# A change to a kernel

A Trainium2 kernel in raw Bass for eight cores. Each change is traced through the code before it is run; then its result is given, and at the end why.

## The inputs

From the reference program:

~~~python
D_MODEL = 1024
BATCH = 4
SEQ = 8192
DEPTH = 1
HEAD_DIM = 64
A_Q_HEADS = 8
A_KV_HEADS = 2
A_HALF_WINDOW = 128
B_HEADS = 8
B_PATTERNS = ((128, 1), (512, 4), (2048, 16))
D_FF = 2816
ROPE_THETA = 10000.0
NORM_EPS = 1e-6
FFN_RES_WEIGHT = 0.5
A_Q_W = A_Q_HEADS * HEAD_DIM
A_KV_W = A_KV_HEADS * HEAD_DIM
B_W = B_HEADS * HEAD_DIM
IN_W = A_Q_W + 2 * A_KV_W + 3 * B_W
MIX_W = A_Q_W + B_W
def setup_inputs(seed: int = 0) -> dict:
    key = jax.random.key(seed)
    ks = jax.random.split(key, 16)
    f32 = jnp.float32
    nrm = lambda k, shape, scale: jax.random.normal(k, shape, f32) * scale
    gain = lambda k: 1.0 + 0.02 * jax.random.normal(k, (DEPTH, D_MODEL), f32)
    x = jax.random.normal(ks[0], (BATCH, SEQ, D_MODEL), f32)
    offsets = jax.random.randint(ks[1], (BATCH, 1), 0, 4096, dtype=jnp.int32)
    positions = (jnp.arange(SEQ, dtype=jnp.int32)[None, :] + offsets).astype(jnp.int32)
    return {
        "x": x,
        "positions": positions,
        "norm_ffn1": gain(ks[2]),
        "w_gate1": nrm(ks[3], (DEPTH, D_MODEL, D_FF), D_MODEL ** -0.5),
        "w_up1": nrm(ks[4], (DEPTH, D_MODEL, D_FF), D_MODEL ** -0.5),
        "w_down1": nrm(ks[5], (DEPTH, D_FF, D_MODEL), D_FF ** -0.5),
        "norm_mix": gain(ks[6]),
        "w_in": nrm(ks[7], (DEPTH, D_MODEL, IN_W), D_MODEL ** -0.5),
        "a_sink": nrm(ks[8], (DEPTH, A_Q_HEADS), 0.5),
        "w_out": nrm(ks[9], (DEPTH, MIX_W, D_MODEL), MIX_W ** -0.5),
        "norm_ffn2": gain(ks[10]),
        "w_gate2": nrm(ks[11], (DEPTH, D_MODEL, D_FF), D_MODEL ** -0.5),
        "w_up2": nrm(ks[12], (DEPTH, D_MODEL, D_FF), D_MODEL ** -0.5),
        "w_down2": nrm(ks[13], (DEPTH, D_FF, D_MODEL), D_FF ** -0.5),
        "norm_final": 1.0 + 0.02 * jax.random.normal(ks[14], (D_MODEL,), f32),
    }
~~~

## The kernel

This version passes the check below. Parts that the changes do not touch are left out, as marked.

~~~python
import contextlib
import math
import numpy as np
import concourse.bass as bass
import concourse.mybir as mybir
from concourse.bass_utils import run_bass_kernel_spmd
F32 = mybir.dt.float32
BF16 = mybir.dt.bfloat16
I32 = mybir.dt.int32
ALU = mybir.AluOpType
AF = mybir.ActivationFunctionType
P = 128
DM = 1024
DFF = 2816
NFC = 22
# ... lines 16 to 19 left out
LOC = 5120
TT = 512
EPS = 1e-6
INW = 2304
# ... lines 24 to 54 left out
def piece(kind, k, q, col, n, kn, blk, outs):
    return dict(kind=kind, k=k, q=q, col=col, n=n, kn=kn, blk=blk, outs=outs)
def batches_b(hf):
# ... lines 58 to 60 left out
    def d1(jj, col, left, right, kn=P):
# ... lines 62 to 65 left out
        if left and right:
            dims = [[q_at(ma + 8) - q_at(ma), 2], [32, 16], [1, 8]]
        else:
            dims = [[32, 16], [1, 8]]
# ... lines 70 to 75 left out
        t0 = -64 + 128 * j if kn == P else 0
        return piece("d1", (t0 - kt0, 1), (q_at(ma) - q_at(qm0), dims), col, n, kn, jj, outs)
    def d4(b, jj, col, left, right, kn=P):
# ... lines 79 to 81 left out
        k0 = 4 * (-64 + 128 * j) + b if kn == P else b
        qd = [[512, 2], [1, P]] if left and right else [[1, P]]
        od = [[32, 2], [P, 4], [1, 32]] if left and right else [[P, 4], [1, 32]]
        return piece("d4", (k0 - kt0, 4), (tl * 512 + b * P, qd), col, n, kn, 17 + 5 * b + jj, [(col, [[1, n]], b, tl * 32, od)])
    def d16(a, b, which, col, kn=P):
        r = 4 * a + b
        m0 = {"L": (64, 192)[hf], "R": (-64, 64)[hf]}[which]
        t0 = 16 * m0 + r if kn == P else r
        blk = 37 + 2 * r + (1 if which == "L" else 0)
        return piece("d16", (t0 - kt0, 16), (b * P + a * 32, [[512, 4], [1, 32]]), col, P, kn, blk, [(col, [[1, P]], b, a * P, [[1, P]])])
    def batch(pieces, kn, masks):
        res.append(dict(pieces=pieces, kn=kn, n=sum(p["n"] for p in pieces), masks=masks))
    for g in range(4):
        ps = [d1(4 * g + i + 1, 256 * i, 1, 1) for i in range(4 if g < 3 else 3)]
        masks = [(0, "LR1", [[0, len(ps)], [1, 256]])]
        if g == 3:
            ps.append(d1(16, 768, 1, 0))
            if hf:
                ps.append(d1(0, 896, 0, 1))
                masks = [(0, "LR1", [[0, 4], [1, 256]])]
            else:
                masks.append((768, "LR1", [[1, P]]))
        batch(ps, P, masks)
    if hf == 0:
        batch([d1(0, 0, 0, 1, 64)] + [d4(b, 0, P + P * b, 0, 1, 64) for b in range(4)], 64,
              [(0, "H1", [[1, P]]), (P, "H4", [[0, 4], [1, P]])])
    for b in range(4):
        ps = [d4(b, jj, 256 * (jj - 1), 1, 1) for jj in (1, 2, 3)] + [d4(b, 4, 768, 1, 0)]
        if hf:
            batch(ps + [d4(b, 0, 896, 0, 1)], P, [(0, "LR4", [[0, 4], [1, 256]])])
        else:
            batch(ps, P, [(0, "LR4", [[0, 3], [1, 256]]), (768, "LR4", [[1, P]])])
    rs = [(a, b) for b in range(4) for a in range(4)]
    if hf:
        for g in range(4):
            ps = []
            for i, (a, b) in enumerate(rs[4 * g:4 * g + 4]):
                ps += [d16(a, b, "L", 256 * i), d16(a, b, "R", 256 * i + P)]
            batch(ps, P, [(0, "LR16", [[0, 4], [1, 256]])])
    else:
        for g in range(2):
            batch([d16(a, b, "L", P * i) for i, (a, b) in enumerate(rs[8 * g:8 * g + 8])], P, [(0, "LR16", [[0, 8], [1, P]])])
        for g in range(2):
            batch([d16(a, b, "R", P * i, 64) for i, (a, b) in enumerate(rs[8 * g:8 * g + 8])], 64, [(0, "H16", [[0, 8], [1, P]])])
    return res
def batches_a(T):
    def pc(j, col, lo, hi):
        ni = hi - lo + 1
# ... lines 130 to 145 stand in the diff
    MASK_AT[_name] = NMASK
    NMASK += _n
def attention_table():
    supers = [dict(kind="B", hf=0, c=h // 2, odd=h % 2, ld=h // 2) for h in range(8)]
    supers += [dict(kind="A", hf=hf, c=c, odd=o, ld=4 + c) for c in range(4) for o in range(2) for hf in range(2)]
    supers += [dict(kind="B", hf=1, c=h // 2, odd=h % 2, ld=8 + h // 2) for h in range(8)]
    batches = []
    ld_end = {}
    for si, su in enumerate(supers):
        su["i"] = si
        if su["kind"] == "B":
# ... lines 157 to 172 left out
        su["end"] = len(batches)
        ld_end[su["ld"]] = len(batches)
    return supers, batches, ld_end
def build_program():
    nc = bass.Bass("TRN2", target_bir_lowering=False)
    def din(name, shape, dt=F32):
        return nc.dram_tensor(name, shape, dt, kind="ExternalInput")
# ... lines 180 to 183 left out
    mask_d = din("masks", [P, NMASK])
# ... lines 185 to 195 left out
    out_d = nc.dram_tensor("out", [OWN, DM], F32, kind="ExternalOutput")
    x1_d = nc.dram_tensor("x1s", [LOC, DM], F32, kind="Internal")
    qk_d = nc.dram_tensor("qks", [NCH, P, LOC], BF16, kind="Internal")
    v_d = nc.dram_tensor("vs", [LOC, VROW], BF16, kind="Internal")
    cat_d = nc.dram_tensor("cats", [32, P, 8, P], BF16, kind="Internal")
    cs_d = nc.dram_tensor("ropes", [3, 32, LOC], F32, kind="Internal")
    rt_d = nc.dram_tensor("rope_tables", [2, P, LOC], F32, kind="Internal")
    rden_d = nc.dram_tensor("rdens", [32, 2048], F32, kind="Internal")
    winb_d = nc.dram_tensor("w_in_b", [DM, INW], BF16, kind="Internal")
    woutb_d = nc.dram_tensor("w_out_b", [DM, DM], BF16, kind="Internal")
    wg2b_d = nc.dram_tensor("w_gate2_b", [DM, DFF], BF16, kind="Internal")
    wu2b_d = nc.dram_tensor("w_up2_b", [DM, DFF], BF16, kind="Internal")
    wd2b_d = nc.dram_tensor("w_down2_b", [DFF, DM], BF16, kind="Internal")
    SUPERS, BATCHES, LD_END = attention_table()
    with contextlib.ExitStack() as stack:
# ... lines 211 to 215 left out
        def A32(off, dims, p0=0, n=P):
            return bass.AP(big32, p0 * ROW32 + off // 4, [[ROW32, n]] + [list(d) for d in dims])
        def A16(off, dims, p0=0, n=P):
            return bass.AP(big16, p0 * ROW16 + off // 2, [[ROW16, n]] + [list(d) for d in dims])
        def AI(off, dims, p0=0, n=P):
            return bass.AP(bigi, p0 * ROW32 + off // 4, [[ROW32, n]] + [list(d) for d in dims])
        def PS32(bank, dims, off=0, p0=0, n=P):
            return bass.AP(ps32, p0 * 4096 + bank * 512 + off, [[4096, n]] + [list(d) for d in dims])
        def PS16(bank, dims, off=0, p0=0, n=P):
            return bass.AP(ps16, p0 * 8192 + bank * 1024 + off, [[8192, n]] + [list(d) for d in dims])
        def DR(t, off, dims):
            return bass.AP(t, off, [list(d) for d in dims])
        def sem(name):
            return stack.enter_context(nc.semaphore(name))
# ... lines 230 to 236 left out
        def ffn_layout(tag, arena, wdr, gain_k, src_d, dst_d, n_tiles, final, weights=None):
# ... lines 238 to 251 left out
            F.junk = arena.get(DM * 2)
            F.gain = arena.get(DM * 4)
            F.fgain = arena.get(DM * 4) if final else None
            F.end = arena.off
# ... lines 256 to 286 left out
        def pool_ffn_weights(e, F):
            for g in range(4):
                for (w_d, o_w) in ((F.wdr[0], F.wg), (F.wdr[1], F.wu)):
                    e.dma_start(out=A16(o_w + g * 704 * 2, [[DFF, NDC], [1, 704]]),
                                in_=DR(w_d, g * 704, [[DFF, P], [P * DFF, NDC], [1, 704]])).then_inc(F.s_w[g], 16)
            e.wait_ge(r_st, 48)
            for hf in range(2):
                e.dma_start(out=A16(F.wd + hf * 11 * DM * 2, [[DM, 11], [1, DM]]),
                            in_=DR(F.wdr[2], hf * 11 * P * DM, [[DM, P], [P * DM, 11], [1, DM]])).then_inc(F.s_wd, 16)
        def ffn_transposes(e, F, k):
# ... lines 297 to 299 left out
            for dc in range(NDC):
                ins = e.transpose(out=PS16(7, [[1, P]], off=dc * P), in_=A16(F.h[k % 2] + dc * P * 2, [[1, P]]),
                                  identity=ident)
            ins.then_inc(F.s_tr, 1)
        def ffn_stats(e, F, k):
# ... lines 305 to 308 left out
            e.activation(out=A16(F.h[k % 2], [[1, DM]]), in_=A32(F.xn[k % 2], [[1, DM]]), func=AF.Square, scale=1.0 / 32.0,
                         accum_out=ss).then_inc(F.s_sq, 1)
            e.wait_ge(F.s_sq, k + 1)
            e.activation(out=ss, in_=ss, func=AF.Sqrt, bias=EPS, scale=1.0).then_inc(F.s_rt, 1)
# ... lines 313 to 326 left out
        def ffn_load_gain(e, F):
            e.dma_start(out=A32(F.gain, [[1, DM]]), in_=DR(gains_d, F.gk * DM, [[0, P], [1, DM]])).then_inc(F.s_gain, 16)
            if F.final:
                e.dma_start(out=A32(F.fgain, [[1, DM]]), in_=DR(gains_d, 3 * DM, [[0, P], [1, DM]])).then_inc(F.s_gain, 16)
        def ffn_load_xn(e, F, k):
# ... lines 332 to 335 left out
            e.dma_start(out=A32(F.xn[k % 2], [[1, DM]]),
                        in_=DR(F.src, k * P * DM, [[DM, P], [1, DM]])).then_inc(F.s_xn[k % 2], 16)
        def pe_ffn(e, F, tail=None):
            for i in range(F.n):
                hT = F.hT[i % 2]
                e.wait_ge(F.s_hT, 4 * i + 4)
                for f in range(NFC):
# ... lines 343 to 348 left out
                    for dc in range(NDC):
                        ins = e.matmul(out=PS32(f % 2, [[1, TT]]), lhsT=A16(F.wg + (dc * DFF + f * P) * 2, [[1, P]]),
                                       rhs=A16(hT + dc * TT * 2, [[1, TT]]), start=(dc == 0), stop=(dc == NDC - 1))
                    ins.then_inc(F.s_g, 1)
                    if n >= 2:
                        e.wait_ge(F.s_a, n - 1)
                    for dc in range(NDC):
                        ins = e.matmul(out=PS32(2 + f % 2, [[1, TT]]), lhsT=A16(F.wu + (dc * DFF + f * P) * 2, [[1, P]]),
                                       rhs=A16(hT + dc * TT * 2, [[1, TT]]), start=(dc == 0), stop=(dc == NDC - 1))
                    ins.then_inc(F.s_u, 1)
# ... lines 359 to 364 left out
                for s in range(4):
                    for hf in range(2):
# ... lines 367 to 369 left out
                        for f in range(NFC):
                            ins = e.matmul(out=PS32(4 + m % 3, [[1, 512]]),
# ... lines 372 to 374 left out
                        ins.then_inc(F.s_d, 1)
                    if tail is not None and i == F.n - 1:
                        tail(s)
        def act_ffn(e, F):
            for i in range(F.n):
                for f in range(NFC):
# ... lines 381 to 384 left out
                    e.activation(out=A32(F.sg, [[1, TT]]), in_=PS32(f % 2, [[1, TT]]), func=AF.Silu).then_inc(F.s_sg, 1)
# ... lines 386 to 391 left out
                if F.final:
                    for s in range(4):
# ... lines 394 to 396 left out
                        e.activation(out=A16(F.junk, [[1, DM]]), in_=A32(F.xr[k % 2], [[1, DM]]), func=AF.Square,
                                     scale=1.0 / 32.0, accum_out=ss).then_inc(F.s_fsq, 1)
                        e.wait_ge(F.s_fsq, k + 1)
                        e.activation(out=ss, in_=ss, func=AF.Sqrt, bias=EPS, scale=1.0).then_inc(F.s_frt, 1)
        def dve_ffn(e, F, tail=None):
            for i in range(F.n):
                for f in range(NFC):
# ... lines 404 to 406 left out
                    e.tensor_tensor(out=A16(F.act + f * TT * 2, [[1, TT]]), in0=A32(F.sg, [[1, TT]]),
                                    in1=PS32(2 + f % 2, [[1, TT]]), op=ALU.mult).then_inc(F.s_a, 1)
# ... lines 409 to 411 left out
                for s in range(4):
# ... lines 413 to 415 left out
                    for hf in range(2):
                        m = 2 * k + hf
                        e.wait_ge(F.s_d, m + 1)
                        xh = A32(xr + hf * 2048, [[1, 512]])
# ... lines 420 to 443 left out
        def sp_ffn(e, F, tail=None, third=None):
            for i in range(F.n):
# ... lines 446 to 449 left out
                for s in range(4):
# ... lines 451 to 455 left out
                    e.dma_start(out=A32(F.xr[k % 2], [[1, DM]]),
                                in_=DR(F.src, k * P * DM, [[DM, P], [1, DM]])).then_inc(F.s_xr[k % 2], 16)
# ... lines 458 to 466 left out
        def dve_rope(e):
            cnt = [0]
            def step(ins):
                cnt[0] += 1
                ins.then_inc(r_ang, 1)
# ... lines 472 to 497 left out
        def act_rope(e):
            fl = lambda o: A32(o, [[1, RN]])
            e.wait_ge(r_ang, 9)
            e.activation(out=fl(R_SIN), in_=fl(R_U), func=AF.Sin, bias=0.0, scale=1.0).then_inc(r_sin, 1)
            e.activation(out=fl(R_NSIN), in_=fl(R_U), func=AF.Sin, bias=0.0, scale=-1.0).then_inc(r_sin, 1)
            e.wait_ge(r_ang, 16)
            e.activation(out=fl(R_COS), in_=fl(R_U), func=AF.Sin, bias=math.pi / 2, scale=1.0).then_inc(r_sin, 1)
# ... lines 505 to 507 left out
        def sp_rope_out(e):
            for i, (o, need) in enumerate(((R_COS, 3), (R_NSIN, 2), (R_SIN, 2))):
                e.wait_ge(r_sin, need)
                e.dma_start(out=DR(cs_d, i * 32 * LOC, [[RN, 4], [LOC, 32], [1, RN]]), in_=A32(o, [[1, RN]])).then_inc(r_st, 16)
        r_rep = sem("rope_spread")
        def sp_rope_spread(e):
            e.wait_ge(r_st, 48)
            for q in range(8):
                j, f = q // 2 % 2, q % 2
                for i, row in ((0, 16 * j), (1, (2 - f) * 32 + 16 * j)):
                    e.dma_start(out=DR(rt_d, (i * P + 16 * q) * LOC, [[LOC, 16], [1, LOC]]),
                                in_=DR(cs_d, row * LOC, [[LOC, 16], [1, LOC]])).then_inc(r_rep, 16)
# ... lines 520 to 527 left out
        pc = Arena(F1.end)
# ... lines 529 to 536 left out
        def pool_casts(e):
            def load(p):
                w, wb, cols, dc, c0, wd, g, s = PIECES[p]
                e.dma_start(out=A32(o_pcf, [[1, wd]]), in_=DR(w, dc * P * cols + c0, [[cols, P], [1, wd]])).then_inc(c_ld, 16)
            def during(i):
# ... lines 542 to 546 left out
                for j in range(NSLOT):
                    n = NSLOT * (i - 1) + j
                    e.wait_ge(F1.s_a, i * NFC + 2 * j + 1)
                    if n < len(PIECES):
# ... lines 551 to 559 left out
                        e.dma_start(out=DR(wb, dc * P * cols + c0, [[cols, P], [1, wd]]), in_=A16(o_pcb, [[1, wd]])).then_inc(s, 16)
                        if n + 1 < len(PIECES):
                            load(n + 1)
                    if n % 3 == 2:
                        w, wb, r, s = CASTS[n // 3]
                        e.dma_start(out=DR(wb, r * P * DM, [[DM, P], [1, DM]]),
                                    in_=DR(w, r * P * DM, [[DM, P], [1, DM]])).then_inc(s, 16)
# ... lines 567 to 625 left out
        def pe_p_transposes(e, k):
# ... lines 627 to 629 left out
            for dc in range(NDC):
                ins = e.transpose(out=PS16(7, [[1, P]], off=dc * P), in_=A16(o_hb[k % 2] + dc * P * 2, [[1, P]]),
                                  identity=ident)
            ins.then_inc(p_tr, 1)
        def pe_proj(e):
            e.wait_ge(p_win, 32)
            for T in range(NT1):
                hT = o_hT2[T % 2]
                e.wait_ge(p_hT, 4 * T + 4)
                for i, ch in enumerate(CHUNKS[T]):
# ... lines 640 to 642 left out
                    for dc in range(NDC):
                        ins = e.matmul(out=PS32(n % 4, [[1, TT]]), lhsT=A16(o_win + (dc * INW + ch * P) * 2, [[1, P]]),
                                       rhs=A16(hT + dc * TT * 2, [[1, TT]]), start=(dc == 0), stop=(dc == NDC - 1))
                    ins.then_inc(p_mm, 1)
                    if i in tr_at(T):
                        pe_p_transposes(e, 4 * (T + 1) + tr_at(T)[i])
                    if i in v_at(T):
# ... lines 650 to 653 left out
                        for dc in range(NDC):
                            ins = e.matmul(out=PS32(4 + v % 2, [[1, 512]]), lhsT=A16(hT + (dc * TT + s * P) * 2, [[1, P]]),
                                           rhs=A16(o_win + (dc * INW + NCH * P) * 2, [[1, 512]]),
                                           start=(dc == 0), stop=(dc == NDC - 1))
                        ins.then_inc(p_vm, 1)
                        if v < NVA:
                            if v:
                                e.wait_ge(p_va, v)
                            for dc in range(NDC):
                                ins = e.matmul(out=PS32(6, [[1, P]]), lhsT=A16(hT + (dc * TT + s * P) * 2, [[1, P]]),
                                               rhs=A16(o_win + (dc * INW + NCH * P + 512) * 2, [[1, P]]),
                                               start=(dc == 0), stop=(dc == NDC - 1))
                            ins.then_inc(p_vam, 1)
        def act_proj(e):
            def stats(k):
# ... lines 669 to 672 left out
                e.activation(out=A16(o_hb[k % 2], [[1, DM]]), in_=A32(o_xa[k % 4], [[1, DM]]), func=AF.Square,
                             scale=1.0 / 32.0, accum_out=ss).then_inc(p_sq, 1)
                e.wait_ge(p_sq, k + 1)
                e.activation(out=ss, in_=ss, func=AF.Sqrt, bias=EPS, scale=1.0).then_inc(p_rt, 1)
            def norm(k):
                e.wait_ge(p_rc, k + 1)
                e.activation(out=A16(o_hb[k % 2], [[1, DM]]), in_=A32(o_xa[k % 4], [[1, DM]]), func=AF.Copy,
                             scale=A32(o_small + 4 * (64 + k), [[1, 1]])).then_inc(p_h, 1)
# ... lines 681 to 693 left out
            for hf in range(2):
                e.dma_start(out=A16(o_win + hf * 4 * INW * 2, [[INW, 4], [1, INW]]),
                            in_=DR(winb_d, hf * 4 * P * INW, [[INW, P], [P * INW, 4], [1, INW]])).then_inc(p_win, 16)
            e.wait_ge(r_rep, 16 * 16)
            for i, o in enumerate((o_cosT, o_sinT)):
                e.dma_start(out=A32(o, [[1, 2 * TT]]), in_=DR(rt_d, i * P * LOC, [[LOC, P], [1, 2 * TT]])).then_inc(p_tab, 16)
# ... lines 700 to 704 left out
            for i, o in enumerate((o_cosT, o_sinT)):
                e.dma_start(out=A32(o + 2 * TT * 4, [[1, LOC - 2 * TT]]),
                            in_=DR(rt_d, i * P * LOC + 2 * TT, [[LOC, P], [1, LOC - 2 * TT]])).then_inc(p_tab2, 16)
            for T in range(NT1):
                for i in range(len(CHUNKS[T])):
                    if i in tr_at(T):
                        ready(4 * (T + 1) + tr_at(T)[i])
                    if i in v_at(T):
# ... lines 713 to 719 left out
                        e.copy(out=A16(row, [[65, 8], [1, 64]]), in_=PS32(4 + v % 2, [[64, 8], [1, 64]])).then_inc(p_v, 1)
                        if v < NVA:
                            e.wait_ge(p_vam, v + 1)
                            e.copy(out=A16(row + VW * 2, [[65, 2], [1, 64]]), in_=PS32(6, [[64, 2], [1, 64]])).then_inc(p_va, 1)
# ... lines 724 to 732 left out
        def dve_proj(e):
            dve_p_recip(e, 5)
            e.wait_ge(p_tab, 32)
            for T in range(NT1):
                if T == 2:
                    e.wait_ge(p_tab2, 32)
                for i, ch in enumerate(CHUNKS[T]):
# ... lines 740 to 747 left out
                    e.tensor_tensor(out=A32(o_tR[n % 2], [[1, TT]]), in0=PS32(n % 4, [[1, TT]]),
                                    in1=A32(o_sinT + T * TT * 4, [[1, TT]]), op=ALU.mult).then_inc(p_raw, 1)
                    e.tensor_tensor(out=A32(o_tC[n % NR], [[1, TT]]), in0=PS32(n % 4, [[1, TT]]),
# ... lines 751 to 753 left out
        def pool_proj(e):
            seq = [(T, ch) for T in range(NT1) for ch in CHUNKS[T]]
            e.wait_ge(p_mm, 1)
            for sl in range(NV):
                e.memset(A16(o_vrow[sl] + 64 * 2, [[65, 10], [1, 1]]), 1.0).then_inc(p_one, 1)
# ... lines 759 to 779 left out
        def sp_xa(e, k):
# ... lines 781 to 784 left out
            e.dma_start(out=A32(o_xa[k % 4], [[1, DM]]),
                        in_=DR(x1_d, k * P * DM, [[DM, P], [1, DM]])).then_inc(p_xa[k % 4], 16)
# ... lines 787 to 790 left out
        def sp_proj(e):
            seq = [(T, ch) for T in range(NT1) for ch in CHUNKS[T]]
            def store(n):
                T, ch = seq[n]
                e.wait_ge(p_add, n + 1)
                e.dma_start(out=DR(qk_d, ch * P * LOC + T * TT, [[LOC, P], [1, TT]]),
# ... lines 797 to 801 left out
            for T in range(NT1):
                for i in range(len(CHUNKS[T])):
# ... lines 804 to 810 left out
                    if i in v_at(T):
# ... lines 812 to 816 left out
                        e.dma_start(out=DR(v_d, v * P * VROW, [[VROW, P], [1, w]]),
                                    in_=A16(o_vrow[v % NV], [[1, w]])).then_inc(p_st[v % NV], 16)
            store(NCHK - 1)
        def proj_done(e):
            for sl in range(NV):
                e.wait_ge(p_st[sl], 16 * len(range(sl, NSUB1, NV)))
            for sl in range(NG):
                e.wait_ge(p_qs[sl], 16 * len(range(sl, NCHK, NG)))
# ... lines 825 to 844 left out
        assert aa.off >= F1.end
# ... lines 846 to 856 left out
        a_sink_s = sem("a_sink")
        a_es = sem("a_exp_sink")
        a_ld = [sem("a_qk_load%d" % i) for i in range(2)]
        a_lkA = sem("a_kA_load")
        a_lv1 = sem("a_vB_d1")
# ... lines 862 to 867 stand in the diff
        a_O = sem("a_pv")
        a_ev = [sem("a_out_copied%d" % b) for b in range(4)]
        ACT_BANKS = (1, 3)
        DVE_BANKS = (0, 2)
        a_rdl = sem("a_den_load")
# ... lines 873 to 877 left out
        NSUP = len(SUPERS)
        NBAT = len(BATCHES)
        LDS = [("B", 0, c) for c in range(4)] + [("A", 0, c) for c in range(4)] + [("B", 1, c) for c in range(4)]
# ... lines 881 to 883 left out
        def load_qk(e, ld):
            kind, hf, c = LDS[ld]
            sl = ld % 2
            ch = c if kind == "A" else 5 + c
            q0, nq = (0, OWN) if kind == "A" else (2048 * hf, 2048)
            e.dma_start(out=A16(o_QE[sl], [[1, nq]], p0=0, n=64),
                        in_=DR(qk_d, ch * P * LOC + q0, [[LOC, 64], [1, nq]])).then_inc(a_ld[sl], 16)
            e.dma_start(out=A16(o_QO[sl], [[1, nq]], p0=64, n=64),
                        in_=DR(qk_d, (ch * P + 64) * LOC + q0, [[LOC, 64], [1, nq]])).then_inc(a_ld[sl], 16)
            if kind == "B":
                k0, nk = (1024, 4096) if hf else (0, 3072)
                e.dma_start(out=A16(o_K[sl], [[1, nk]]),
                            in_=DR(qk_d, (9 + c) * P * LOC + k0, [[LOC, P], [1, nk]])).then_inc(a_ld[sl], 16)
        def vblocks(e, blk, nblk, blk_step, tok, tok_step, blk_tok, s, n=P):
            e.dma_start(out=A16(v_at_block(blk), [[blk_step * VW, nblk], [1, VW]], n=n),
                        in_=DR(v_d, tok * VROW, [[tok_step * VROW, n], [blk_tok * VROW, nblk], [1, VW]])).then_inc(s, 16)
# ... lines 900 to 927 stand in the diff
                su = bt["su"]
                sl = su["ld"] % 2
                if i == 0 or BATCHES[i - 1]["su"]["ld"] != su["ld"]:
                    e.wait_ge(a_ld[sl], LD_CNT[su["ld"]])
                    if su["kind"] == "A":
# ... lines 933 to 935 left out
                qb = o_QO[sl] if su["odd"] else o_QE[sl]
                kb = o_kA if su["kind"] == "A" else o_K[sl]
                for p in bt["pieces"]:
                    ins = e.matmul(out=PS32(2 * (i % 2), [[1, p["n"]]], off=p["col"], n=p["kn"]),
                                   lhsT=A16(kb + p["k"][0] * 2, [[p["k"][1], p["kn"]]]),
                                   rhs=A16(qb + p["q"][0] * 2, p["q"][1]), start=True, stop=True, skip_group_check=True)
                ins.then_inc(a_S, 1)
            def values(i):
                bt = BATCHES[i]
                su = bt["su"]
                isB = su["kind"] == "B"
# ... lines 947 to 955 stand in the diff
                for p, (col, cdims, bank, off, dims) in outs:
                    b = bank if isB else bt["tl"]
                    fresh = bt["first"] and b not in touched
                    if fresh:
                        touched.add(b)
                        if su["i"]:
                            e.wait_ge(a_ev[b], su["i"])
                    lhsT = (A16(v_at_block(p["blk"]) + h * 130, [[1, 65]], n=p["kn"]) if isB else
                            A16(o_vA + (p["blk"] * 130 + su["odd"] * 65) * 2, [[1, 65]], n=p["kn"]))
                    ins = e.matmul(out=PS32(4 + b, dims, off=off, n=65), lhsT=lhsT,
                                   rhs=A16(o_pT[i % NPT] + col * 2, cdims, n=p["kn"]),
                                   start=fresh, stop=False, skip_group_check=True)
                ins.then_inc(a_O, 1)
# ... lines 969 to 980 left out
        def copy_out(e, bt, b):
            su = bt["su"]
            out = A32(o_HB[su["i"] % NHB] + b * 2048, [[1, 512]], n=65)
            src = PS32(4 + b, [[1, 512]], n=65)
            if su["kind"] == "B":
                return e.copy(out=out, in_=src) if b in ACT_BANKS else e.tensor_copy(out, src)
            es = A32(o_es + 4 * (su["c"] + 4 * su["odd"]), [[1, 1]], n=65)
            if b in ACT_BANKS:
                return e.activation(out=out, in_=src, func=AF.Identity, bias=es, scale=1.0)
            return e.tensor_scalar(out=out, in0=src, scalar1=es, scalar2=None, op0=ALU.add)
        def act_attn(e):
            def evac(i):
# ... lines 993 to 995 left out
                if set(bt["ends"]) & set(ACT_BANKS):
                    e.wait_ge(a_O, i + 1)
# ... lines 998 to 1002 left out
            for i, bt in enumerate(BATCHES):
                e.wait_ge(a_S, i + 1)
                if i >= NPT:
                    e.wait_ge(a_O, i - NPT + 1)
                e.activation(out=A16(o_pT[i % NPT], [[1, bt["n"]]], n=bt["kn"]),
                             in_=PS32(2 * (i % 2), [[1, bt["n"]]], n=bt["kn"]), func=AF.Exp, scale=0.125).then_inc(a_E, 1)
# ... lines 1009 to 1019 left out
        def dve_attn(e):
            def evac(i):
# ... lines 1022 to 1024 left out
                if set(bt["ends"]) & set(DVE_BANKS):
                    e.wait_ge(a_O, i + 1)
# ... lines 1027 to 1031 left out
            def normalize(s):
                su = SUPERS[s]
# ... lines 1034 to 1036 left out
                if su["kind"] == "B":
                    dims, out = [[1, 2048]], [[1, 2048]]
                else:
                    dims, out = [[512, 4], [32, 16], [1, 32]], [[32, 4], [P, 16], [1, 32]]
                e.tensor_tensor(out=A16(o_CT[s % 2], out, n=64), in0=A32(o_HB[s % NHB], dims, n=64),
                                in1=A32(o_RB[s % 2], dims, n=64), op=ALU.mult).then_inc(a_cm, 1)
# ... lines 1043 to 1049 left out
            for su in SUPERS:
                due[su["end"] + 5] = su["i"]
                late[su["end"] + 12] = su["i"]
            for i in range(NBAT + 13):
                if i < NBAT:
                    bt = BATCHES[i]
# ... lines 1056 to 1062 stand in the diff
                if 1 <= i <= NBAT and BATCHES[i - 1]["ends"]:
                    if BATCHES[i - 1]["su"]["i"] == 8 and BATCHES[i - 1]["tl"] == 0:
                        e.wait_ge(a_es, 1)
                    evac(i - 1)
                if i in due:
                    recip(due[i])
                if i in late:
# ... lines 1070 to 1075 stand in the diff
                            in_=A16(o_CT[s % 2], [[P, 16], [1, P]], n=64)).then_inc(a_cs[s % 2], 16)
        def sp_attn_first(e):
            for sl in range(NV):
                e.wait_ge(p_st[sl], 16 * len(range(sl, 17, NV)))
            load_v(e, 0, ("d1",))
            for sl in range(NG):
                e.wait_ge(p_qs[sl], 16 * len(range(sl, CHUNK0[5] + 10, NG)))
            for sl in range(2):
                e.wait_ge(F1.s_st[sl], 16 * 2 * F1.n)
            e.wait_ge(a_zq, 2)
            load_qk(e, 0)
        def sp_attn(e):
# ... lines 1088 to 1090 left out
            load_v(e, 0, ("d4", "d16"))
            e.wait_ge(a_zq, 4)
            load_qk(e, 1)
            e.dma_start(out=A16(o_kA, [[1, 33 * P]]), in_=DR(qk_d, 4 * P * LOC, [[LOC, P], [1, 33 * P]])).then_inc(a_lkA, 16)
            e.dma_start(out=A16(o_vA, [[130, 33], [1, 130]]),
                        in_=DR(v_d, VW, [[VROW, P], [P * VROW, 33], [1, 130]])).then_inc(a_lvA, 16)
            for s, su in enumerate(SUPERS):
# ... lines 1098 to 1101 left out
                if su["end"] == LD_END[su["ld"]] and su["ld"] + 2 < len(LDS):
                    e.wait_ge(a_O, su["end"])
                    load_qk(e, su["ld"] + 2)
                e.wait_ge(a_rd, s + 1)
                e.dma_start(out=DR(rden_d, s * 2048, [[16, P], [1, 16]]), in_=A32(o_RD[s % 2], [[1, 16]])).then_inc(a_rst, 16)
                e.wait_ge(a_rst, 16 * (s + 1))
                if s >= 2:
# ... lines 1109 to 1116 stand in the diff
                                in_=DR(woutb_d, 0, [[DM, P], [P * DM, NDC], [1, DM]])).then_inc(o_wo_s, 16)
        def attn_done(e):
            for sl in range(2):
                e.wait_ge(a_cs[sl], 16 * (NSUP // 2))
        ar = Arena(F1.wg)
        g_wg = ar.get(NDC * DFF * 2)
        g_act = ar.get(NFC * TT * 2)
        g_sg = ar.get(TT * 4)
        assert ar.off <= o_wo
        ar = Arena(o_wo + NDC * DM * 2)
        g_wu = ar.get(NDC * DFF * 2)
        g_wd = ar.get(NFC * DM * 2)
        g_hT = ar.get(NDC * TT * 2)
        g_xn = [ar.get(DM * 4) for _ in range(2)]
        g_xr = [ar.get(DM * 4) for _ in range(2)]
# ... lines 1132 to 1138 stand in the diff
        o_r = sem("o_resid")
        o_st = [sem("o_store%d" % i) for i in range(2)]
        g_s_w = [sem("g_gate_up_w%d" % g) for g in range(4)]
        g_s_wd = sem("g_down_w")
        g_s_gain = sem("g_final_gain")
        g_s_sq = sem("g_sumsq")
        g_s_rt = sem("g_root")
        g_s_rc = sem("g_recip")
        g_s_h = sem("g_h")
# ... lines 1148 to 1158 left out
        g_s_frc = sem("g_fin_recip")
        g_s_fo = sem("g_fin_out")
        g_s_st = [sem("g_store%d" % i) for i in range(2)]
        def rows(t_d, k):
            hf, b, a = k // 16, k // 4 % 4, k % 4
# ... lines 1164 to 1176 stand in the diff
                e.wait_ge(g_s_h, k + 1)
                if k:
                    e.wait_ge(g_s_hT, k)
                for dc in range(NDC):
                    ins = e.transpose(out=PS16(7, [[1, P]], off=dc * P), in_=A16(g_h + dc * P * 2, [[1, P]]), identity=ident)
                ins.then_inc(g_s_tr, 1)
# ... lines 1183 to 1188 left out
            for i in range(NT2):
                e.wait_ge(g_s_hT, 4 * i + 4)
                e.wait_ge(o_r, 8 * (i + 1))
                for f in range(NFC):
# ... lines 1193 to 1198 left out
                    for dc in range(NDC):
                        ins = e.matmul(out=PS32(f % 2, [[1, TT]]), lhsT=A16(g_wg + (dc * DFF + f * P) * 2, [[1, P]]),
                                       rhs=A16(g_hT + dc * TT * 2, [[1, TT]]), start=(dc == 0), stop=(dc == NDC - 1))
                    ins.then_inc(g_s_g, 1)
                    if n >= 2:
                        e.wait_ge(g_s_a, n - 1)
                    for dc in range(NDC):
                        ins = e.matmul(out=PS32(2 + f % 2, [[1, TT]]), lhsT=A16(g_wu + (dc * DFF + f * P) * 2, [[1, P]]),
                                       rhs=A16(g_hT + dc * TT * 2, [[1, TT]]), start=(dc == 0), stop=(dc == NDC - 1))
                    ins.then_inc(g_s_u, 1)
# ... lines 1209 to 1211 left out
                for s in range(4):
# ... lines 1213 to 1216 left out
                    for hf in range(2):
# ... lines 1218 to 1220 left out
                        for f in range(NFC):
                            ins = e.matmul(out=PS32(4 + m % 3, [[1, 512]]), lhsT=A16(g_act + (f * TT + s * P) * 2, [[1, P]]),
                                           rhs=A16(g_wd + (f * DM + hf * 512) * 2, [[1, 512]]), start=(f == 0), stop=(f == NFC - 1))
                        ins.then_inc(g_s_d, 1)
                if i + 1 < NT2:
                    transposes(4 * (i + 1) + 3)
        def act_last(e):
            junk = A16(g_sg, [[1, DM]])
# ... lines 1229 to 1235 stand in the diff
            def norm(k):
# ... lines 1237 to 1243 stand in the diff
                e.copy(out=A16(g_hT + (k % 4) * P * 2, [[TT, NDC], [1, P]]),
                       in_=PS16(7, [[P, NDC], [1, P]])).then_inc(g_s_hT, 1)
            e.wait_ge(c_gu, 16 * 64)
            gate_up_weights(e, 0)
            for s in range(4):
# ... lines 1249 to 1253 left out
            for i in range(NT2):
                for f in range(NFC):
# ... lines 1256 to 1259 left out
                    e.activation(out=A32(g_sg, [[1, TT]]), in_=PS32(f % 2, [[1, TT]]), func=AF.Silu).then_inc(g_s_sg, 1)
                e.wait_ge(g_s_a, (i + 1) * NFC)
                for s in range(4):
# ... lines 1263 to 1270 left out
                    e.activation(out=junk, in_=A32(g_xr[k % 2], [[1, DM]]), func=AF.Square, scale=1.0 / 32.0,
                                 accum_out=ss).then_inc(g_s_fsq, 1)
                    e.wait_ge(g_s_fsq, k + 1)
                    e.activation(out=ss, in_=ss, func=AF.Sqrt, bias=EPS, scale=1.0).then_inc(g_s_frt, 1)
                if i + 1 < NT2:
# ... lines 1276 to 1293 stand in the diff
                    e.wait_ge(g_s_sg, n + 1)
                    e.wait_ge(g_s_u, n + 1)
                    e.tensor_tensor(out=A16(g_act + f * TT * 2, [[1, TT]]), in0=A32(g_sg, [[1, TT]]),
                                    in1=PS32(2 + f % 2, [[1, TT]]), op=ALU.mult).then_inc(g_s_a, 1)
                for s in range(4):
# ... lines 1299 to 1303 left out
                    for hf in range(2):
                        m = 2 * k + hf
                        e.wait_ge(g_s_d, m + 1)
                        xh = A32(xr + hf * 2048, [[1, 512]])
                        e.scalar_tensor_tensor(out=xh, in0=PS32(4 + m % 3, [[1, 512]]), scalar=0.5, in1=xh,
                                               op0=ALU.mult, op1=ALU.add).then_inc(g_s_r, 1)
                    ss = A32(o_small + 4 * (128 + k), [[1, 1]])
                    xa = A32(xr, [[1, DM]])
# ... lines 1312 to 1323 stand in the diff
                if k + 4 < NSUB2:
                    store_x(k + 4)
                e.wait_ge(g_s_fo, k + 1)
                e.dma_start(out=rows(out_d, k), in_=A32(g_xr[k % 2], [[1, DM]])).then_inc(g_s_st[k % 2], 16)
        def gate_up_weights(e, g):
            for (w_d, o_w) in ((wg2b_d, g_wg), (wu2b_d, g_wu)):
                e.dma_start(out=A16(o_w + g * 704 * 2, [[DFF, NDC], [1, 704]]),
# ... lines 1331 to 1356 stand in the diff
            e.dma_start(out=A32(g_fgain, [[1, DM]]), in_=DR(gains_d, 3 * DM, [[0, P], [1, DM]])).then_inc(g_s_gain, 16)
            e.wait_ge(c_wd2, 16 * 22)
            for hf in range(2):
                e.dma_start(out=A16(g_wd + hf * 11 * DM * 2, [[DM, 11], [1, DM]]),
                            in_=DR(wd2b_d, hf * 11 * P * DM, [[DM, P], [P * DM, 11], [1, DM]])).then_inc(g_s_wd, 16)
            for i in range(NT2):
# ... lines 1363 to 1365 left out
                if more:
                    load_cat(4 * i + 4)
                    load_x(4 * i + 4)
                    load_x(4 * i + 5)
                for s in range(4):
                    if more and s < 3:
                        load_cat(4 * i + 5 + s)
                    if more and s < 2:
                        load_x(4 * i + 6 + s)
# ... lines 1375 to 1418 left out
        def _(e):
# ... lines 1420 to 1430 left out
            for sl in range(2):
                e.wait_ge(g_s_st[sl], 16 * (NSUB2 // 2))
    return nc
def _masks():
# ... lines 1435 to 1443 left out
        return (c[None, :] <= k).astype(np.float32)
    def H(c):
        m = np.zeros((P, P), np.float32)
        m[0:64] = R(c)[64:128]
        return m
# ... lines 1449 to 1455 stand in the diff
    cols = []
    for c in range(4):
        cols += [c * 64 + d, (c + 4) * 64 + d]
    cols += [512 + d, 576 + d]
    cols += [768 + h * 64 + d for h in range(8)]
# ... lines 1461 to 1463 left out
def _w_out_order():
    rows = []
    for c in range(4):
        rows += [np.arange(c * 64, c * 64 + 64), np.arange((c + 4) * 64, (c + 4) * 64 + 64)]
    return np.concatenate(rows + [np.arange(512, 1024)])
# ... lines 1469 to 1473 left out
def make_in_maps(inputs):
# ... lines 1475 to 1481 left out
    masks = _masks()
    common = {
        "invf": invf, "ident": ident, "masks": masks, "gains": np.ascontiguousarray(gains),
# ... lines 1485 to 1496 left out
    for c in range(8):
        b, hf = c // 2, c % 2
# ... lines 1499 to 1504 left out
        m = dict(common)
# ... lines 1506 to 1515 left out
        b, hf = c // 2, c % 2
# ... lines 1517 to 1522 left out
~~~

## The check

Each version is built for the chip and then run in the instruction-level simulator with its race detector on. The run must end, and the outputs must be finite and agree with the reference within bounds. A version can fail by a data race, a semaphore race, a deadlock, NaN or inf, wrong values, a read of memory that it has not written, or a refusal by the build. The simulator fills memory that was never written with NaN and refuses most reads of bytes that still belong to an earlier tile.

## Change 1, to the kernel above

~~~diff
--- before.py
+++ after.py
@@ -130,16 +130,16 @@
         return piece("a", (P * (4 * T + j), 1), (T * 512 + 8 * lo, [[8, ni], [32, 16], [1, 8]]), col, P * ni, P, 4 * T + j,
                      [(col, [[1, P * ni]], 0, 8 * lo, [[8, ni], [32, 16], [1, 8]])])
     if T:
-        one = [pc(1, 0, 0, 2), pc(-1, 384, 0, 0), pc(2, 512, 1, 3), pc(4, 896, 3, 3)]
-        name = "A0"
+        one = [pc(-1, 0, 0, 0), pc(1, 128, 0, 2), pc(2, 512, 1, 3), pc(4, 896, 3, 3)]
+        m1 = (0, "A0", [[384, 3], [1, 256]])
     else:
         one = [pc(1, 0, 0, 2), pc(4, 384, 3, 3), pc(2, 512, 1, 3)]
-        name = "A1"
+        m1 = (0, "A1", [[1, 896]])
     two = [pc(0, 0, 0, 1), pc(3, 256, 2, 3)]
     n1 = sum(p["n"] for p in one)
-    return [dict(pieces=one, kn=P, n=n1, masks=[(0, name, [[1, n1]])]),
-            dict(pieces=two, kn=P, n=512, masks=[(0, "A2", [[1, 512]])])]
-MASKS = (("LR1", 256), ("LR4", 256), ("LR16", 256), ("H1", 128), ("H4", 128), ("H16", 128), ("A0", 1024), ("A1", 896), ("A2", 512))
+    return [dict(pieces=one, kn=P, n=n1, masks=[m1]),
+            dict(pieces=two, kn=P, n=512, masks=[(128, "A2", [[1, 256]])])]
+MASKS = (("LR1", 256), ("LR4", 256), ("LR16", 256), ("H1", 128), ("H4", 128), ("H16", 128), ("A0", 1024), ("A1", 896), ("A2", 256))
 MASK_AT = {}
 NMASK = 0
 for _name, _n in MASKS:
@@ -862,6 +862,9 @@
         a_lv4 = sem("a_vB_d4")
         a_lv16 = sem("a_vB_d16")
         a_lvA = sem("a_vA_load")
+        a_lw1 = sem("a_vB_d1_second")
+        a_lw4 = sem("a_vB_d4_second")
+        a_lw16 = sem("a_vB_d16_second")
         a_S = sem("a_scores")
         a_E = sem("a_exp")
         a_M = sem("a_masked")
@@ -900,28 +903,35 @@
         def load_v(e, hf, kinds, part=None):
             if "d1" in kinds:
                 if hf:
-                    vblocks(e, 0, 17, 1, 1984, 1, 128, a_lv1)
+                    vblocks(e, 0, 9, 1, 1984, 1, 128, a_lw1)
+                    vblocks(e, 9, 8, 1, 1984 + 9 * 128, 1, 128, a_lw1)
                 else:
                     vblocks(e, 1, 16, 1, 64, 1, 128, a_lv1)
                     vblocks(e, 0, 1, 1, 0, 1, 128, a_lv1, n=64)
             if "d4" in kinds:
                 for b in range(4) if part is None else (part,):
                     if hf:
-                        vblocks(e, 17 + 5 * b, 5, 1, 1792 + b, 4, 512, a_lv4)
+                        vblocks(e, 17 + 5 * b, 5, 1, 1792 + b, 4, 512, a_lw4)
                     else:
                         vblocks(e, 17 + 5 * b + 1, 4, 1, 256 + b, 4, 512, a_lv4)
                 if not hf:
                     vblocks(e, 17, 4, 5, 0, 4, 1, a_lv4, n=64)
             if "d16" in kinds:
                 if part in (None, 0):
-                    vblocks(e, 38, 16, 2, 3072 if hf else 1024, 16, 1, a_lv16)
+                    if hf:
+                        vblocks(e, 38, 8, 2, 3072, 16, 1, a_lw16)
+                        vblocks(e, 54, 8, 2, 3080, 16, 1, a_lw16)
+                    else:
+                        vblocks(e, 38, 16, 2, 1024, 16, 1, a_lv16)
                 if part in (None, 1):
                     if hf:
-                        vblocks(e, 37, 16, 2, 1024, 16, 1, a_lv16)
+                        vblocks(e, 37, 8, 2, 1024, 16, 1, a_lw16)
+                        vblocks(e, 53, 8, 2, 1032, 16, 1, a_lw16)
                     else:
                         vblocks(e, 37, 16, 2, 0, 16, 1, a_lv16, n=64)
         V_SECOND = {8: ("d1", None), 9: ("d4", 0), 10: ("d4", 1), 11: ("d4", 2), 12: ("d4", 3), 13: ("d16", 0), 14: ("d16", 1)}
-        V_CNT = {0: {"d1": 32, "d4": 80, "d16": 32}, 1: {"d1": 48, "d4": 144, "d16": 64}}
+        V_CNT = {0: {"d1": (a_lv1, 32), "d4": (a_lv4, 80), "d16": (a_lv16, 32)},
+                 1: {"d1": (a_lw1, 32), "d4": (a_lw4, 64), "d16": (a_lw16, 64)}}
         def pe_attn(e):
             def scores(i):
                 bt = BATCHES[i]
@@ -947,9 +957,10 @@
                 h = 2 * su["c"] + su["odd"]
                 e.wait_ge(a_M, i + 1)
                 if su["i"] in (0, 24):
-                    for kind, s in (("d1", a_lv1), ("d4", a_lv4), ("d16", a_lv16)):
+                    for kind in ("d1", "d4", "d16"):
                         if any(p["kind"] == kind for p in bt["pieces"]):
-                            e.wait_ge(s, V_CNT[su["hf"]][kind])
+                            s, n = V_CNT[su["hf"]][kind]
+                            e.wait_ge(s, n)
                 elif bt["first"] and su["i"] == 8:
                     e.wait_ge(a_lvA, 16)
                 outs = [(p, o) for p in bt["pieces"] for o in p["outs"]]
@@ -1056,7 +1067,7 @@
                     e.wait_ge(a_E, i + 1)
                     for mi, (col, name, dims) in enumerate(bt["masks"]):
                         n0 = dims[-1][1]
-                        pd = [[n0, dims[0][1]], [1, n0]] if len(dims) == 2 else dims
+                        pd = [[n0, dims[0][1]], [1, n0]] if dims[0][0] == 0 else dims
                         pa = A16(o_pT[i % NPT] + col * 2, pd, n=bt["kn"])
                         ins = e.tensor_tensor(out=pa, in0=pa, in1=A16(o_msk + MASK_AT[name] * 2, dims, n=bt["kn"]), op=ALU.mult)
                     ins.then_inc(a_M, 1)
@@ -1070,6 +1081,10 @@
                     normalize(late[i])
         def pool_attn(e):
             for s, su in enumerate(SUPERS):
+                if s == 8:
+                    e.wait_ge(a_O, SUPERS[7]["end"])
+                if s in V_SECOND:
+                    load_v(e, 1, (V_SECOND[s][0],), V_SECOND[s][1])
                 ch = su["c"] + (0 if su["kind"] == "A" else 4)
                 e.wait_ge(a_cm, s + 1)
                 e.dma_start(out=DR(cat_d, (su["hf"] * 16 * P + 64 * su["odd"]) * 1024 + ch * P, [[1024, 64], [P * 1024, 16], [1, P]]),
@@ -1109,8 +1124,6 @@
                     e.wait_ge(a_cm, s - 1)
                 e.dma_start(out=A32(o_RB[s % 2], [[1, 2048]], n=64),
                             in_=DR(rden_d, s * 2048, [[0, 64], [1, 2048]])).then_inc(a_rb, 16)
-                if s in V_SECOND:
-                    load_v(e, 1, V_SECOND[s][0], V_SECOND[s][1])
                 if s == 25:
                     e.wait_ge(c_wout, 16 * 8)
                     e.dma_start(out=A16(o_wo, [[DM, NDC], [1, DM]]),
@@ -1132,7 +1145,13 @@
         g_h = ar.get(DM * 2)
         g_cat = ar.get(DM * 2)
         g_fgain = ar.get(DM * 4)
+        def g_cat_at(k):
+            return g_act + k * DM * 2 if k < 4 else g_cat
+        def g_x_at(k):
+            return g_act + 4 * DM * 2 + (k - 2) * DM * 4 if k in (2, 3) else g_xn[k % 2]
         o_wo_s = sem("o_wout")
+        o_cl0 = [sem("o_cat_first%d" % i) for i in range(4)]
+        o_xl0 = [sem("o_x_first%d" % i) for i in range(4)]
         o_cl = sem("o_cat_load")
         o_xl = [sem("o_x_load%d" % i) for i in range(2)]
         o_mm = sem("o_proj")
@@ -1164,13 +1183,16 @@
             return DR(t_d, (2048 * hf + 4 * a + b) * DM, [[16 * DM, P], [1, DM]])
         def pe_last(e):
             def oproj(k):
-                e.wait_ge(o_cl, 16 * (k + 1))
+                if k < 4:
+                    e.wait_ge(o_cl0[k], 16)
+                else:
+                    e.wait_ge(o_cl, 16 * (k - 3))
                 for hh in range(2):
                     m = 2 * k + hh
                     if m >= 4:
                         e.wait_ge(o_r, m - 3)
                     for cc in range(NDC):
-                        ins = e.matmul(out=PS32(m % 4, [[1, 512]]), lhsT=A16(g_cat + cc * P * 2, [[1, P]]),
+                        ins = e.matmul(out=PS32(m % 4, [[1, 512]]), lhsT=A16(g_cat_at(k) + cc * P * 2, [[1, P]]),
                                        rhs=A16(o_wo + (cc * DM + hh * 512) * 2, [[1, 512]]), start=(cc == 0), stop=(cc == NDC - 1))
                     ins.then_inc(o_mm, 1)
             def transposes(k):
@@ -1229,7 +1251,7 @@
             def stats(k):
                 ss = A32(o_small + 4 * k, [[1, 1]])
                 e.wait_ge(o_r, 2 * k + 2)
-                e.activation(out=junk, in_=A32(g_xn[k % 2], [[1, DM]]), func=AF.Square, scale=1.0 / 32.0,
+                e.activation(out=junk, in_=A32(g_x_at(k), [[1, DM]]), func=AF.Square, scale=1.0 / 32.0,
                              accum_out=ss).then_inc(g_s_sq, 1)
                 e.wait_ge(g_s_sq, k + 1)
                 e.activation(out=ss, in_=ss, func=AF.Sqrt, bias=EPS, scale=1.0).then_inc(g_s_rt, 1)
@@ -1237,7 +1259,7 @@
                 e.wait_ge(g_s_rc, k + 1)
                 if k:
                     e.wait_ge(g_s_tr, k)
-                e.activation(out=A16(g_h, [[1, DM]]), in_=A32(g_xn[k % 2], [[1, DM]]), func=AF.Copy,
+                e.activation(out=A16(g_h, [[1, DM]]), in_=A32(g_x_at(k), [[1, DM]]), func=AF.Copy,
                              scale=A32(o_small + 4 * k, [[1, 1]])).then_inc(g_s_h, 1)
             def evac(k):
                 e.wait_ge(g_s_tr, k + 1)
@@ -1276,18 +1298,22 @@
                     evac(4 * i + 7)
         def dve_last(e):
             def add(k):
-                e.wait_ge(o_xl[k % 2], 16 * (k // 2 + 1))
+                if k < 4:
+                    e.wait_ge(o_xl0[k], 16)
+                else:
+                    e.wait_ge(o_xl[k % 2], 16 * (k // 2 - 1))
                 for hh in range(2):
                     m = 2 * k + hh
                     e.wait_ge(o_mm, m + 1)
-                    xh = A32(g_xn[k % 2] + hh * 2048, [[1, 512]])
+                    xh = A32(g_x_at(k) + hh * 2048, [[1, 512]])
                     e.tensor_tensor(out=xh, in0=PS32(m % 4, [[1, 512]]), in1=xh, op=ALU.add).then_inc(o_r, 1)
                 ss = A32(o_small + 4 * k, [[1, 1]])
                 e.wait_ge(g_s_rt, k + 1)
                 e.reciprocal(out=ss, in_=ss).then_inc(g_s_rc, 1)
             for s in range(4):
                 add(s)
-            e.wait_ge(g_s_gain, 16)
+            for sl in range(2):
+                e.wait_ge(o_st[sl], 32)
             for i in range(NT2):
                 for f in range(NFC):
                     n = i * NFC + f
@@ -1312,12 +1338,14 @@
                     e.wait_ge(g_s_frt, k + 1)
                     e.reciprocal(out=ss, in_=ss).then_inc(g_s_frc, 1)
                     e.wait_ge(g_s_frc, k + 1)
+                    if k == 0:
+                        e.wait_ge(g_s_gain, 16)
                     e.scalar_tensor_tensor(out=xa, in0=xa, scalar=ss, in1=A32(g_fgain, [[1, DM]]), op0=ALU.mult,
                                            op1=ALU.mult).then_inc(g_s_fo, 1)
         def pool_last(e):
             def store_x(k):
                 e.wait_ge(o_r, 2 * k + 2)
-                e.dma_start(out=rows(x1_d, k), in_=A32(g_xn[k % 2], [[1, DM]])).then_inc(o_st[k % 2], 16)
+                e.dma_start(out=rows(x1_d, k), in_=A32(g_x_at(k), [[1, DM]])).then_inc(o_st[k % 2], 16)
             for s in range(4):
                 store_x(s)
             for k in range(NSUB2):
@@ -1331,26 +1359,22 @@
                             in_=DR(w_d, g * 704, [[DFF, P], [P * DFF, NDC], [1, 704]])).then_inc(g_s_w[g], 16)
         def sp_last(e):
             def load_cat(k):
-                if k:
+                if k > 4:
                     e.wait_ge(o_mm, 2 * k)
-                e.dma_start(out=A16(g_cat, [[1, DM]]), in_=DR(cat_d, k * P * 1024, [[1024, P], [1, 1024]])).then_inc(o_cl, 16)
+                e.dma_start(out=A16(g_cat_at(k), [[1, DM]]), in_=DR(cat_d, k * P * 1024, [[1024, P], [1, 1024]])).then_inc(o_cl0[k] if k < 4 else o_cl, 16)
             def load_x(k):
-                if k >= 2:
+                if k >= 4:
                     e.wait_ge(o_st[k % 2], 16 * (k // 2))
                     e.wait_ge(g_s_h, k - 1)
-                e.dma_start(out=A32(g_xn[k % 2], [[1, DM]]), in_=rows(x1_d, k)).then_inc(o_xl[k % 2], 16)
+                e.dma_start(out=A32(g_x_at(k), [[1, DM]]), in_=rows(x1_d, k)).then_inc(o_xl0[k] if k < 4 else o_xl[k % 2], 16)
             def load_xr(k):
-                e.wait_ge(o_st[k % 2], 16 * (k // 2 + 1))
+                e.wait_ge(o_st[k % 2], max(32, 16 * (k // 2 + 1)))
                 if k >= 2:
                     e.wait_ge(g_s_st[k % 2], 16 * (k // 2))
                 e.dma_start(out=A32(g_xr[k % 2], [[1, DM]]), in_=rows(x1_d, k)).then_inc(g_s_xr[k % 2], 16)
-            load_cat(0)
-            load_x(0)
-            load_x(1)
-            for k in range(1, 4):
+            for k in range(4):
                 load_cat(k)
-                if k < 3:
-                    load_x(k + 1)
+                load_x(k)
             e.wait_ge(c_gu, 16 * 64)
             for g in range(1, 4):
                 gate_up_weights(e, g)
@@ -1449,7 +1473,7 @@
     M = np.ones((P, P), np.float32)
     l, r = L(c1), R(c1)
     parts = {"LR1": [l, r], "LR4": [L(c4), R(c4)], "LR16": [L(nat), R(nat)], "H1": [H(c1)], "H4": [H(c4)], "H16": [H(nat)],
-             "A0": [l, M, r, r, l, M, r, l], "A1": [l, M, r, l, l, M, r], "A2": [M, r, l, M]}
+             "A0": [r, l, M, r, l, M, r, l], "A1": [l, M, r, l, l, M, r], "A2": [r, l]}
     return np.ascontiguousarray(np.concatenate([np.concatenate(parts[n], 1) for n, _ in MASKS], 1))
 def _w_in_order():
     d = np.concatenate([np.arange(0, 16), np.arange(32, 48), np.arange(16, 32), np.arange(48, 64)])
~~~

### Trace

1. The hunks, in order.
 - `batches_a`: the order of `one` for T>0, masks A0 and A2, and A2's width 512→256.
 - Three new semaphores, `a_lw1`, `a_lw4`, `a_lw16`.
 - `load_v` for hf=1 split into smaller DMAs on those semaphores; `V_CNT` holds pairs.
 - `values` waits through the pairs.
 - DVE mask loop: `pd` chosen by `dims[0][0] == 0`.
 - `pool_attn` issues the second V loads; `sp_attn` drops them.
 - `g_cat_at`, `g_x_at`: first four cat tiles and x tiles 2, 3 placed in `g_act`; semaphores `o_cl0`, `o_xl0`.
 - `oproj`, `stats`, `norm`, `add`, `store_x` use them; the DVE `g_s_gain` wait moves and an `o_st` wait of 32 comes in.
 - `load_cat`, `load_x`, `load_xr` and the sp_last prologue.
 - `_masks`: A0 and A2 contents.

2. Masks, T>0. Pieces: pc(-1) at column 0, n=128; pc(1) at 128, n=384; pc(2) at 512, n=384; pc(4) at 896, n=128. The sum is 1024. pc(1) ends at 512, so no piece crosses the 512-column bank line. The old A0 `[l,M,r,r,l,M,r,l]` gave pc(1)=l,M,r, pc(-1)=r, pc(2)=l,M,r, pc(4)=l. The new `[r,l,M,r,l,M,r,l]` matches the new order.
 Mask dims `[[384,3],[1,256]]` read mask columns 0–255, 384–639, 768–1023, that is r,l / r,l / r,l. The skipped 256–383 and 640–767 are M, all ones. On the data side, `dims[0][0]` is 384, so `pd = dims`, the same columns from col 0. These agree.

3. T=0. `m1=(0,"A1",[[1,896]])`: `dims[0][0]` is 1, so `pd=dims`. For B masks such as `[[0,4],[1,256]]`, `dims[0][0]` is 0, giving `[[256,4],[1,256]]`, and H1 `[[1,P]]` stays. Does any B mask have two dims with a first step other than 0? The printed ones all have 0.
 A2: `two` is pc(0,0..1) at 0 (M,r) and pc(3,2..3) at 256 (l,M). The old mask was M,r,l,M. Columns 128–383 hold r,l; new A2 is `[r,l]`, 256 wide, applied at col 128. Correct. Unmasked columns 0–127 and 384–511 are exp output written by ACT. PE waits `a_M` i+1, which follows DVE's wait `a_E` i+1, so they are covered too. NMASK shrinks by 256; `_masks` concatenates by MASKS order, with A0 1024, A1 896, A2 256. Consistent.

4. pc order and `fresh`. All A pieces go to bank `tl`; the first piece of a first batch has start=True. For T>0 the first piece is now pc(-1), n=128, instead of pc(1). The Trainium skill's PSUM page says `first_mm` clears the bits of the whole bank over the quadrants written, and later matmuls overwrite where clear. Does a smaller first output matter? The clear is bank-wide and both use n=65, hence the same quadrants. Later pieces overwrite or add per column. Order does not matter. In the scores, every piece is start=True into its own columns, each with a single matmul.

5. V loads for hf=1. d1: 9 blocks from block 0 at token 1984, then 8 from block 9 at 1984+1152. That makes blocks 0–16, 17 in all. Two DMAs give 32; `V_CNT[1]["d1"]` is 32. d4: four parts, one DMA each, 64. d16 part 0: 38,40,…,52 at tokens 3072+0..7, then 54..68 at 3080; `blk_tok` is 1. part 1: 37..51 from 1024, 53..67 from 1032. Four DMAs, 64. Old hf=0 counts: d1 2×16=32; d4 4+1=5, 80; d16 2, 32. Old second counts 48, 144, 64 were cumulative, so the new ones agree. Each wait asks for the full total of its semaphore, so no partial count passes.

6. `load_v` call: `load_v(e, 1, (V_SECOND[s][0],), part)`. The old call passed a string, "d1"; `"d1" in "d1"` worked as a substring. The tuple also works. Every s in 8..14 runs.

7. Ordering of the V overwrite. Does the pool wait before overwriting V still read by supers 0–7? At s==8 `e.wait_ge(a_O, SUPERS[7]["end"])`. `a_O` rises once per batch on PE's last matmul; PE matmuls complete in order. Good. Earlier hf=0 loads were waited by PE in super 0, before any `a_O` covering super 7. Are all kinds waited in super 0? Its batches include d1, d4 and d16 pieces, and H batches too, so all three. Reads of `v_d` by Pool: `v_d` was stored by SP in projection; Pool waits `a_O` at 8, which follows PE's wait on hf=0 V loads. Those loads were issued after `p_st` waits for only the first 17 in `sp_attn_first`; the d4/d16 loads come after lines 1088–1090, left out. An SP order is then carried: `a_lv16` waited by PE implies SP passed its earlier waits, presumably the whole `proj_done`. Also `a_lvA` for A reads 33 blocks. d4 hf=0 needs tokens to about 2303 and d16 to 3071, so only the left-out lines could cover tokens up to 5119. In the old code, the SP queue had the same lines before its V loads. Pool's path through `a_O` covers whatever SP waited before issuing `load_v(0, d4/d16)`. Those lines sit just before that call, so the transfer is whole, whatever they hold.

8. Deadlock on Pool? At s=8 it waits `a_O` of super 7's end, while its earlier iteration waited `a_cm` 8, later anyway in program terms. V loads at s=14 are issued after s=13's `a_cm` ≥14; PE needs V at super 24. Normalization of super 13 depends on batches up to its end plus 12, no dependence on 24. SP's own chain is free. No cycle. Pool DMA descriptors: d16 is 128×8 rows of 130·4 elements per DMA, 1024 rows; the split halves the former 2048, consistent with the ring carveout named by the skill's hang page.

9. Last phase layout. `g_act` holds NFC·TT·2 = 22528 bytes. Cat tiles 0–3: 4×2048 = 8192. x 2 and 3 at 8192 and 12288, ending 16384. It fits. `g_act` lies in the arena `ar` that starts at `F1.wg`, after `g_wg` (45056 bytes), below `o_wo`. What lived there during attention? `ar` reuses the region from `F1.wg` on; attention's own arena `aa` is left out in part.  Before it, `attn_done` waits for every cat store, hence for every `a_cm`, every `a_rb` load and every V load PE consumed. Cat loads must follow `attn_done` in any case, since they read `cat_d`; the new prologue starts with `load_cat(0)` too.

10. Who reads the `g_act` slots, and does DVE's first `g_act` write at i=0 come too early?
 - Cats 0–3 are read by PE; `add(3)` waits `o_mm` ≥ 8 first.
 - x2, x3 are read by `norm` on ACT; DVE waits `g_s_u` ≥ 1, which PE raises after `g_s_hT` ≥ 4, after transpose 3, after `g_s_h` ≥ 4. Stats precede norm through `g_s_rc`.
 - x2, x3 are read by store DMAs; the new `o_st[sl]` ≥ 32 waits cover stores 0, 2 and 1, 3.
 Store 4 needs `o_r` ≥ 10, hence `add(4)`, after that wait, so 32 is the exact total. Closed.

11. The two xn slots. load_x(4) into `g_xn[0]`: waits `o_st[0]` ≥ 32 and `g_s_h` ≥ 3; store 0 and norm 0 are done. load_x(5): `o_st[1]` ≥ 32, `g_s_h` ≥ 4. load_x(6): `o_st[0]` ≥ 48 and `g_s_h` ≥ 5, so norm 4 is done. `add(4)` waits `o_xl[0]` ≥ 16·(2−1)=16, `add(5)` 16, `add(6)` 32. Middle k=16: 16·7=112, the seventh even load from 4 (4,6,…,16). Last k=31: 16·14=224, loads 5..31 are 14. Correct.

12. `load_xr(0)`: stores 0 and 2 may now both be in flight on `o_st[0]`. Would ≥ 16 be met by mixed increments, as the skill's DMA page warns? `max(32, …)` asks for both. k=1 likewise. k=4 asks 48; store 6 follows load_x(6), which waited 48, so nothing mixes. Closed.

13. Cat after the first four: `load_cat(4)` has no wait and goes to `g_cat`, untouched until then. `oproj(4)` waits `o_cl` ≥ 16. `load_cat(5)` waits `o_mm` ≥ 10, after oproj 4. `oproj(31)` waits 448 = 28 loads. One load in flight at a time.

14. Moved `g_s_gain` wait: the only printed reader of `g_fgain` is DVE's final multiply, and the wait at k==0 stands just before it. SP issues that load after `c_gu` waits with no need of DVE's later work; `load_xr(0)` needs only stores 0–3. No cycle. Does any wait of the prologue vanish with hidden cover? The old load_x(2) wait on `o_st` and `g_s_h` guarded `g_xn[0]`, which x2 no longer uses.

15. Eleven semaphores are added; the total cannot be formed from the printed lines, and of the 256 on the core some are reserved.

16. Weighing: masks, V counts, slot reuse and semaphore totals all close. The riskiest new access is the first activation write over x2, x3 and cats in `g_act`, closed by `e.wait_ge(o_st[sl], 32)` with `o_mm` and `g_s_u`. Second is Pool's read of `v_d`, ordered through `a_O`, with unseen lines 1088–1090 behind it. The forecast is a pass.

Verdict before the run: it passes the check (chance of passing: 85 in 100).

### Result

The version passed the check. It also gave the right result on a Trainium2 chip.

## Why change 1 passed

A near version failed with a semaphore race:

~~~text
SemaphoreRace: PE (I-13015) waits for semaphore $198 o_cat_load >= 16, which can be met by SP (I-28546) (incremented it to 16) and also by SP (I-28550) (incremented it to 48): on hardware the wait may pass after either.
~~~

From that version to this one:

~~~diff
--- before.py
+++ after.py
@@ -1151,4 +1151,6 @@
             return g_act + 4 * DM * 2 + (k - 2) * DM * 4 if k in (2, 3) else g_xn[k % 2]
         o_wo_s = sem("o_wout")
+        o_cl0 = [sem("o_cat_first%d" % i) for i in range(4)]
+        o_xl0 = [sem("o_x_first%d" % i) for i in range(4)]
         o_cl = sem("o_cat_load")
         o_xl = [sem("o_x_load%d" % i) for i in range(2)]
@@ -1182,5 +1184,8 @@
         def pe_last(e):
             def oproj(k):
-                e.wait_ge(o_cl, 16 * (k + 1))
+                if k < 4:
+                    e.wait_ge(o_cl0[k], 16)
+                else:
+                    e.wait_ge(o_cl, 16 * (k - 3))
                 for hh in range(2):
                     m = 2 * k + hh
@@ -1294,5 +1299,8 @@
         def dve_last(e):
             def add(k):
-                e.wait_ge(o_xl[k % 2], 16 * (k // 2 + 1))
+                if k < 4:
+                    e.wait_ge(o_xl0[k], 16)
+                else:
+                    e.wait_ge(o_xl[k % 2], 16 * (k // 2 - 1))
                 for hh in range(2):
                     m = 2 * k + hh
@@ -1354,12 +1362,12 @@
                 if k > 4:
                     e.wait_ge(o_mm, 2 * k)
-                e.dma_start(out=A16(g_cat_at(k), [[1, DM]]), in_=DR(cat_d, k * P * 1024, [[1024, P], [1, 1024]])).then_inc(o_cl, 16)
+                e.dma_start(out=A16(g_cat_at(k), [[1, DM]]), in_=DR(cat_d, k * P * 1024, [[1024, P], [1, 1024]])).then_inc(o_cl0[k] if k < 4 else o_cl, 16)
             def load_x(k):
                 if k >= 4:
                     e.wait_ge(o_st[k % 2], 16 * (k // 2))
                     e.wait_ge(g_s_h, k - 1)
-                e.dma_start(out=A32(g_x_at(k), [[1, DM]]), in_=rows(x1_d, k)).then_inc(o_xl[k % 2], 16)
+                e.dma_start(out=A32(g_x_at(k), [[1, DM]]), in_=rows(x1_d, k)).then_inc(o_xl0[k] if k < 4 else o_xl[k % 2], 16)
             def load_xr(k):
-                e.wait_ge(o_st[k % 2], 16 * (k // 2 + 1))
+                e.wait_ge(o_st[k % 2], max(32, 16 * (k // 2 + 1)))
                 if k >= 2:
                     e.wait_ge(g_s_st[k % 2], 16 * (k // 2))
~~~

The easiest place to break was the prologue of `sp_last`. `for k in range(4):` now issues four cat loads and four x loads with no wait between them. The old `load_cat` held each load after the first behind `e.wait_ge(o_mm, 2 * k)`, so one was in flight.

The near version kept one counter: `.then_inc(o_cl, 16)` for every cat load and `e.wait_ge(o_cl, 16 * (k + 1))` in `oproj`. Its message says the wait for 16 on `o_cat_load` can be met by I-28546, or by I-28550, which brings the count to 48. By their counts, the first and third increments of 16, these are `load_cat(0)` and `load_cat(2)`, four instructions apart in the alternating order. The rule is in the message and on the Trainium skill's DMA page: with two DMAs in flight on one semaphore, increments of the later one can fill the count before the earlier one has landed.

This version gives each early load its own semaphore, `o_cl0[k]`, waited for its whole 16. `o_cl` serves loads 4 to 31, one in flight at a time. `o_xl0[k]` does the same for x, where loads 0 and 2 shared `o_xl[0]` in the near version; its message does not report that sharing. `max(32, ...)` in `load_xr` covers paired stores.

The trace in hindsight. The forecast was right. Steps 10 to 13 decided it: slot reuse in `g_act` and the totals on `o_st`, `o_xl` and `o_cl`. Step 12 applied the shared-semaphore rule, but only to `load_xr`. No step asked what would happen to the four early cat loads on one counter, nor quoted `e.wait_ge(o_cl0[k], 16)` as the answer, and that is where the near version failed. Recounts agree: 112, 224, 448, 16384 of 22528 bytes, eleven semaphores. Step 6 is false for `d16`: `"d1" in "d16"` is also true of strings, so the old call at s = 13 and s = 14 issued the d1 load again on `a_lv1`, past the 48 that step 5 takes for the old total. The tuple ends those repeated loads, and the new counts in step 5 hold. Step 7 rested on the unprinted lines before `load_v`, with "presumably the whole proj_done" a guess; step 9 on the unprinted part of the attention arena; step 15 on a total that is not printed. The result settles those three doubts.

To carry over. When a change lets several DMAs fly at once where a wait used to separate them, check that each has its own semaphore, or that every wait on a shared one counts each increment that is ordered neither after that wait nor after the increments it counts.
